# A change to a kernel

A Trainium2 kernel in Tile. Each change is traced through the code before it is run; then its result is given, and at the end why.

## The inputs

From the reference program:

~~~python
D_MODEL = 2048
BATCH = 1
SEQ = 256
DEPTH = 1
D_HEAD = 128
NSA_HEADS = 8
NSA_KV_GROUPS = 2
NSA_Q_PER_KV = NSA_HEADS // NSA_KV_GROUPS
SB_HEADS = 8
MIX_WIDTH = (NSA_HEADS + SB_HEADS) * D_HEAD
NSA_KV_WIDTH = NSA_KV_GROUPS * D_HEAD
IN_WIDTHS = (NSA_HEADS * D_HEAD,) + (NSA_KV_WIDTH,) * 6 + (NSA_HEADS * 3,) + (SB_HEADS * D_HEAD,) * 3
IN_COLS = sum(IN_WIDTHS)
CMP_LEN = 32
CMP_STRIDE = 16
SEL_LEN = 64
SEL_TOPK = 16
WINDOW = 512
Q_BLOCK = 128
T5_BUCKETS = 32
T5_MAX_DIST = 128
N_MEM = 256
MEM_HEADS = 4
MEM_HEAD_DIM = 128
PEER_N_KEYS = 128
PEER_N_EXPERTS = PEER_N_KEYS * PEER_N_KEYS
PEER_HEADS = 8
PEER_TOPK = 16
PEER_D_KEY = 256
PEER_TOK_BLOCK = 128
RMS_EPS = 1e-6
NEG_INF = -1e30
BIG = 1e9
kernel_name = 'hybrid_nsa_stickbreak_peer'
_drawn_inputs = setup_inputs
def setup_inputs(seed: int = 0) -> dict:
    key = jax.random.key(seed)
    ks = jax.random.split(key, 24)
    def nrm(k, shape, scale):
        return jax.random.normal(k, shape, jnp.float32) * scale
    def gain(k, shape):
        return 1.0 + 0.02 * jax.random.normal(k, shape, jnp.float32)
    L = DEPTH
    return {
        'x': nrm(ks[0], (BATCH, SEQ, D_MODEL), 1.0),
        'mem': nrm(ks[1], (BATCH, N_MEM, D_MODEL), 1.0),
        't5_table': nrm(ks[2], (T5_BUCKETS, NSA_HEADS), 0.2),
        'norm_mix': gain(ks[3], (L, D_MODEL)),
        'w_in': nrm(ks[4], (L, D_MODEL, IN_COLS), D_MODEL ** -0.5),
        'cmp_pos_k': nrm(ks[5], (L, CMP_LEN, D_HEAD), 0.02),
        'cmp_w1_k': nrm(ks[6], (L, CMP_LEN * D_HEAD, D_HEAD), (CMP_LEN * D_HEAD) ** -0.5),
        'cmp_w2_k': nrm(ks[7], (L, D_HEAD, D_HEAD), D_HEAD ** -0.5),
        'cmp_pos_v': nrm(ks[8], (L, CMP_LEN, D_HEAD), 0.02),
        'cmp_w1_v': nrm(ks[9], (L, CMP_LEN * D_HEAD, D_HEAD), (CMP_LEN * D_HEAD) ** -0.5),
        'cmp_w2_v': nrm(ks[10], (L, D_HEAD, D_HEAD), D_HEAD ** -0.5),
        'w_out': nrm(ks[11], (L, MIX_WIDTH, D_MODEL), MIX_WIDTH ** -0.5),
        'norm_mem_q': gain(ks[12], (L, D_MODEL)),
        'norm_mem_kv': gain(ks[13], (L, D_MODEL)),
        'w_mem_q': nrm(ks[14], (L, D_MODEL, MEM_HEADS * MEM_HEAD_DIM), D_MODEL ** -0.5),
        'w_mem_k': nrm(ks[15], (L, D_MODEL, MEM_HEADS * MEM_HEAD_DIM), D_MODEL ** -0.5),
        'w_mem_v': nrm(ks[16], (L, D_MODEL, MEM_HEADS * MEM_HEAD_DIM), D_MODEL ** -0.5),
        'w_mem_o': nrm(ks[17], (L, MEM_HEADS * MEM_HEAD_DIM, D_MODEL), (MEM_HEADS * MEM_HEAD_DIM) ** -0.5),
        'norm_ffn': gain(ks[18], (L, D_MODEL)),
        'peer_w_q': nrm(ks[19], (L, D_MODEL, PEER_HEADS * PEER_D_KEY), D_MODEL ** -0.5),
        'peer_sub_keys': nrm(ks[20], (L, PEER_HEADS, 2, PEER_N_KEYS, PEER_D_KEY // 2), (PEER_D_KEY // 2) ** -0.5),
        'peer_u': nrm(ks[21], (L, PEER_N_EXPERTS, D_MODEL), D_MODEL ** -0.5),
        'peer_v': nrm(ks[22], (L, PEER_N_EXPERTS, D_MODEL), (PEER_HEADS * PEER_TOPK) ** -0.5),
        'norm_final': gain(ks[23], (D_MODEL,)),
    }
def setup_inputs(seed=0):
    import zlib
    import numpy as np
    out = dict(_drawn_inputs(seed))
    spreads = {}
    factors = {'norm_mix': 5.058,
     'cmp_pos_k': 8.0,
     'cmp_pos_v': 8.0,
     'norm_mem_q': 8.0,
     'norm_mem_kv': 8.0,
     'norm_ffn': 54.727,
     'norm_final': 8.292}
    for name, (base, spread) in spreads.items():
        noise = np.random.default_rng([zlib.crc32(name.encode()), seed]).standard_normal(out[name].shape)
        drawn = base * np.exp(spread * noise) if base else spread * noise
        out[name] = __import__('jax').numpy.asarray(drawn.astype(out[name].dtype))
    for name, factor in factors.items():
        out[name] = (out[name] * factor).astype(out[name].dtype)
    return out
~~~

## The kernel

This version passes the check below. Parts that the changes do not touch are left out, as marked.

~~~python
import math
from contextlib import ExitStack
import numpy as np
import concourse.bass as bass
import concourse.tile as tile
from concourse import mybir
F32 = mybir.dt.float32
F32R = mybir.dt.float32r
U32 = mybir.dt.uint32
BF16 = mybir.dt.bfloat16
SYNC = mybir.DependencyInfo(mybir.DependencyClass.Sync, mybir.DependencyReason.DATA)
AF = mybir.ActivationFunctionType
ALU = mybir.AluOpType
AX = mybir.AxisListType
T = 256
D = 2048
KD = D // 128
# ... lines 18 to 24 left out
GROUP = 8
# ... lines 26 to 34 left out
class Layer:
# ... lines 36 to 40 left out
        t = self.st.tile([128, 4 * W], F32, tag="raw", name="raw", bufs=RAW)[:, :HALF]
# ... lines 42 to 45 left out
    def parts(self, raw, eng=None):
        nc = self.nc
        hi = self.st.tile([128, HALF], F32R, tag="hi", name="hi", bufs=HI)
        nc.scalar.activation(hi, raw, AF.Copy)
        lo = self.st.tile([128, HALF], F32R, tag="lo", name="lo", bufs=LO)
        self.last_lo = (eng or nc.vector).tensor_tensor(out=lo, in0=raw, in1=hi.bitcast(F32), op=ALU.subtract)
        return hi, lo
    def scaled(self, raw, val):
        nc = self.nc
        hi = self.st.tile([128, HALF], F32R, tag="hi", name="hi", bufs=HI)
        nc.scalar.activation(hi, raw, AF.Copy, scale=val)
        lo = self.st.tile([128, HALF], F32R, tag="lo", name="lo", bufs=LO)
        self.last_lo = nc.vector.scalar_tensor_tensor(lo, raw, val, hi.bitcast(F32), op0=ALU.mult, op1=ALU.subtract)
        return hi, lo
    def fm_mm(self, ps, hi, lo, pair, ks, first, last, m=128):
        mm = self.nc.tensor.matmul
        for n, k in enumerate(ks):
            mm(ps, hi[:, n * m:(n + 1) * m], pair[:, k, :], start=first and n == 0, stop=False)
# ... lines 64 to 75 left out
    def fm_block(self, tiles, pair, engs=(None, None)):
# ... lines 77 to 88 left out
    def join(self, ps, out):
        nc = self.nc
        nc.scalar.activation(out, ps[:, T:], AF.Copy)
        nc.vector.tensor_add(out, out, ps[:, :T])
    def acc(self, shape):
        return self.accp.tile(shape, F32, tag="acc", name="acc", bufs=3)
    def tm_block(self, tiles, pair, hook=None):
# ... lines 96 to 114 left out
    def make_pair(self, pair, k, src, g):
        nc = self.nc
        nc.scalar.activation(pair[:, k, :T], src, AF.Copy, scale=g)
# ... lines 118 to 134 left out
    def square_sum(self, src, ssq, first, pool):
# ... lines 136 to 139 left out
        if first:
# ... lines 141 to 144 left out
    def run(self):
        nc, tc, a = self.nc, self.tc, self.a
        with ExitStack() as top:
            enter = top.enter_context
            self.accs = ExitStack()
            self.accp = self.accs.enter_context(tc.tile_pool(name="accp", bufs=3, space=bass.MemoryType.PSUM))
            self.cst = enter(tc.tile_pool(name="cst", bufs=1))
            self.dram = enter(tc.tile_pool(name="dram", bufs=1, space=bass.MemoryType.DRAM))
            self.st = enter(tc.tile_pool(name="st", bufs=1))
            self.pb = enter(tc.tile_pool(name="pb", bufs=1))
# ... lines 155 to 158 left out
            self.gs = c.tile([128, 4, KD], F32, name="gs")
            self.rstd = c.tile([128, T], F32, name="rstd")
            self.rstd_c = c.tile([128, 2], F32, name="rstd_c")
            nc.gpsimd.dma_start(self.gs, a["gains"])
# ... lines 163 to 165 left out
            self.hres = self.dram.tile([128, KD, T], F32, name="hres")
# ... lines 167 to 172 left out
    def front(self):
        nc, tc, a = self.nc, self.tc, self.a
        with ExitStack() as es:
# ... lines 176 to 185 left out
            def mem_pair(q):
# ... lines 187 to 191 left out
                for k in range(2 * q, 2 * q + 2):
                    self.make_pair(pair, k, memT[:, k, :], self.gs[:, 1, k:k + 1])
# ... lines 194 to 197 left out
            for tb in range(2):
                nc.scalar.activation(vm[:, tb, :], p[tb], AF.Copy)
            xp = self.pb.tile([128, KD, 2 * T], F32R, tag="pairb", name="pair_x")
            ssq_m, ssq = ssq, fp.tile([128, T], F32, tag="half", name="ssq_x", bufs=2)
            xT = fp.tile([128, KD, T], F32, tag="big", name="xT")
            for b in range(4):
                xs = xT[:, b * 4:(b + 1) * 4, :]
                nc.sync.dma_start(xs, a["xT"][:, b * 4:(b + 1) * 4, :])
# ... lines 206 to 209 left out
                for n in range(4):
                    k = b * 4 + n
                    self.make_pair(xp, k, xs[:, n, :], self.gs[:, 0, k:k + 1])
                self.join(p, kmT[:, b, :])
                self.square_sum(xs, ssq, b == 0, fp)
# ... lines 215 to 233 left out
            def clear(n=1, after=None):
                for _ in range(min(n, len(todo))):
                    dst = todo.pop(0)
                    ins = nc.gpsimd.dma_start(dst, zero[:, :dst.shape[2]].unsqueeze(1).to_broadcast(list(dst.shape)))
                    tc.add_manual_dep(ins.ins, (after or self.last_lo).ins.name, SYNC, reason="not ahead of the loads")
# ... lines 239 to 260 left out
            for tb in range(2):
                nc.scalar.activation(vt[:, tb, :], p[tb], AF.Copy, scale=rstd_t[:, tb:tb + 1])
# ... lines 263 to 270 left out
            for cb in range(2):
                p = self.tm_block([a["w_vsb"][cb, q] for q in range(8)], xp)
                for tb in range(2):
                    nc.scalar.activation(v_sb[:, tb, cb * 512:(cb + 1) * 512], p[tb], AF.Copy,
                                         scale=rstd_t[:, tb:tb + 1])
# ... lines 276 to 294 left out
            hp = self.pb.tile([128, KD, 2 * T], F32R, tag="pairb", name="pair_h")
            for b in range(KD):
                p = self.fm_block(a["w_out"][b], op)
                t = fp.tile([128, T], F32, tag="half", name="half", bufs=2)
                nc.scalar.activation(t, p[:, T:], AF.Copy)
# ... lines 300 to 303 left out
                self.make_pair(hp, b, hT[:, b, :], self.gs[:, 2, b:b + 1])
# ... lines 305 to 308 left out
            scale = fp.tile([128, 2], F32, name="scale_q")
            self.rstd_columns(ssq, scale)
            nc.vector.tensor_scalar_mul(scale, scale, SCALE)
            neg = fp.tile([128, 2], F32, name="scale_n")
            nc.vector.tensor_scalar_mul(neg, scale, -1.0)
            om = fp.tile([128, 4, 2 * T], F32R, tag="om", name="pair_om")
            qms = []
            for h in range(4):
# ... lines 317 to 319 left out
                self.mem_head(h, qm, scale, neg, kmT, vm, om)
            ssq = self.rstd
            self.x3 = self.pb.tile([128, KD, 2 * T], F32R, tag="pairb", name="pair_f")
            for b2 in range(8):
                hi, lo = self.split(a["w_mem_o"][b2], nc.gpsimd if b2 % 2 else None)
                for n in range(2):
# ... lines 326 to 329 left out
                    self.make_pair(self.x3, b, hT[:, b, :], self.gs[:, 3, b:b + 1])
            for q in range(4):
                self.square_sum(hT[:, q * 4:(q + 1) * 4, :], ssq, q == 0, fp)
            for q in range(4):
                nc.gpsimd.dma_start(self.hres[:, q * 4:(q + 1) * 4, :], hT[:, q * 4:(q + 1) * 4, :])
# ... lines 335 to 337 left out
        for tb in range(2):
# ... lines 339 to 343 left out
    def bias_table(self):
# ... lines 345 to 358 left out
        for tb in range(2):
# ... lines 360 to 366 left out
        def turned():
            for tb in range(2):
                for h in range(0, 8, 2):
                    p = self.ps.tile([128, 2, T], F32, tag="lg", name="ps_turn", bufs=2)
                    nc.tensor.matmul(p, turn, rev[:, tb, h:h + 2, :], start=True, stop=True)
                    nc.scalar.activation(self.bias[:, tb, h:h + 2, :], p, AF.Copy)
# ... lines 373 to 415 left out
    def gates(self, xp):
# ... lines 417 to 419 left out
        hi = self.st.tile([128, HALF], F32R, tag="hi", name="wgh", bufs=HI)[:, :KD * 24]
        nc.scalar.activation(hi, src, AF.Copy)
# ... lines 422 to 424 left out
        self.fm_mm(p, hi, lo, xp, range(KD), True, True, m=24)
# ... lines 426 to 430 left out
        for tb in range(2):
# ... lines 432 to 449 left out
    def nsa(self, g, tb, qT, kv, vt, gates, op):
# ... lines 451 to 456 left out
        for n, name in enumerate(("k_slc", "k_win")):
# ... lines 458 to 468 left out
            for sb in range(tb + 1):
# ... lines 470 to 474 left out
                nc.scalar.activation(eT, pt, AF.Copy)
# ... lines 476 to 496 left out
        nc.scalar.activation(eT[:N_CMP], pt[:N_CMP], AF.Copy)
# ... lines 498 to 500 left out
    def out_pair(self, op, hs, tq, src):
        nc = self.nc
        hi = op[:, hs, tq]
        nc.scalar.activation(hi, src, AF.Copy)
        return nc.vector.tensor_tensor(out=op[:, hs, T + tq.start:T + tq.stop], in0=src, in1=hi.bitcast(F32),
                                       op=ALU.subtract)
    def stick(self, h, q, k, v_sb, sbm, tri, op):
        nc, fp, ps = self.nc, self.fp, self.ps
        pz = ps.tile([128, 512], F32, tag="lg", name="ps_z", bufs=2)
        nc.tensor.matmul(pz[:, :256], k[:, :128], q, start=True, stop=True)
        nc.tensor.matmul(pz[:, 256:384], k[:, 128:], q[:, 128:], start=True, stop=True)
        w = lambda tag: fp.tile([128, 384], F32, tag=tag, name=tag, bufs=2)
        z = w("z1")
        nc.vector.scalar_tensor_tensor(z, pz[:, :384], SCALE, sbm, op0=ALU.mult, op1=ALU.add)
        u = w("z2")
        nc.scalar.activation(u, z, AF.Abs)
        nc.scalar.activation(u, u, AF.Exp, scale=-1.0)
        nc.scalar.activation(u, u, AF.Ln, bias=1.0)
        sp = u
        nc.vector.scalar_tensor_tensor(sp, z, 0.0, u, op0=ALU.max, op1=ALU.add)
        pc = ps.tile([128, 512], F32, tag="lg", name="ps_c", bufs=2)
        nc.tensor.matmul(pc[:, :384], tri, sp, start=True, stop=False)
        nc.tensor.matmul(pc[:, 128:256], self.ones, sp[:, 256:384], start=False, stop=True)
        nc.vector.tensor_sub(z, z, pc[:, :384])
        nc.scalar.activation(z, z, AF.Exp)
        po = ps.tile([128, 512], F32, tag="po", name="ps_so", bufs=1)
        nc.tensor.matmul(po[:, :256], v_sb[:, 0, h * 128:(h + 1) * 128], z[:, :256], start=True, stop=False)
        nc.tensor.matmul(po[:, 128:256], v_sb[:, 1, h * 128:(h + 1) * 128], z[:, 256:384],
                         start=False, stop=True)
        return self.out_pair(op, 8 + h, slice(0, T), po[:, :256])
    def mem_head(self, h, qm, scale, neg, kmT, vm, om):
        nc, fp, ps = self.nc, self.fp, self.ps
        pl = ps.tile([128, 2, T], F32, tag="lg", name="ps_ml", bufs=2)
        for tb in range(2):
            nc.tensor.matmul(pl[:, tb, :], qm[:, tb * 128:(tb + 1) * 128], kmT[:, h, :], start=True, stop=True)
        m = fp.tile([128, 2], F32, tag="mm", name="mm", bufs=2)
        nc.vector.tensor_reduce(out=m, in_=pl, axis=AX.X, op=ALU.max)
        nc.vector.tensor_mul(m, m, neg)
        e = fp.tile([128, 2, T], F32, tag="l", name="em", bufs=2)
        z = fp.tile([128, 2], F32, tag="mz", name="mz", bufs=2)
        for tb in range(2):
            nc.scalar.activation(e[:, tb, :], pl[:, tb, :], AF.Exp, bias=m[:, tb:tb + 1], scale=scale[:, tb:tb + 1],
                                 accum_out=z[:, tb:tb + 1])
        nc.vector.reciprocal(z, z)
        for tb in range(2):
            nc.vector.tensor_scalar_mul(e[:, tb, :], e[:, tb, :], z[:, tb:tb + 1])
        pt = ps.tile([128, 512], F32, tag="tp", name="ps_mt", bufs=1)
        for mb in range(2):
            for tb in range(2):
                nc.tensor.transpose(pt[:, mb * 256 + tb * 128:mb * 256 + (tb + 1) * 128],
                                    e[:, tb, mb * 128:(mb + 1) * 128], self.ident)
        eT = fp.tile([128, 512], F32, tag="pT", name="eTm", bufs=2)
        nc.scalar.activation(eT, pt, AF.Copy)
        po = ps.tile([128, 512], F32, tag="po", name="ps_mo", bufs=1)
        for mb in range(2):
            nc.tensor.matmul(po[:, :256], vm[:, mb, h * 128:(h + 1) * 128], eT[:, mb * 256:(mb + 1) * 256],
                             start=mb == 0, stop=mb == 1)
        self.out_pair(om, h, slice(0, T), po[:, :256])
    def peer(self):
        nc, tc, a = self.nc, self.tc, self.a
        with ExitStack() as es:
            self.ba = ba = es.enter_context(tc.tile_pool(name="ba", bufs=1, reuse_waits="tile"))
            self.gw = es.enter_context(tc.tile_pool(name="gw", bufs=1, reuse_waits="tile"))
            self.buf = []
            self.total = [ba.tile([128, 128], F32, name="total%d" % tb) for tb in range(2)]
            self.place = [ba.tile([128, 128], U32, name="place%d" % tb) for tb in range(2)]
            token = ba.tile([128, 2], F32, name="token")
            nc.gpsimd.dma_start(token, a["token"])
            self.token = token
            self.listing = False
            puts = self.puts = []
            def some(n):
                for _ in range(n):
                    if puts:
                        puts.pop(0)()
            with ExitStack() as e2:
                ps = self.ps = e2.enter_context(tc.tile_pool(name="ups", bufs=2, reuse_waits="tile", space=bass.MemoryType.PSUM))
                pieces = []
                with tc.tile_pool(name="tk", bufs=1, reuse_waits="tile") as tk:
                    self.tk = tk
                    self.gate = [tk.tile([128, 128], F32, name="gate%d" % tb) for tb in range(2)]
                    self.spot = [tk.tile([128, 128], F32, name="spot%d" % tb) for tb in range(2)]
                    self.vt = [tk.tile([128, T], F32, name=n) for n in ("norm_v", "norm_t")]
                    self.vt2 = [tk.tile([128, 2], F32, name=n) for n in ("norm_v2", "norm_t2")]
                    self.rstd_columns(self.rstd, self.rstd_c, "sc", 2)
                    self.rstd_rows(self.rstd, self.rstd, "sc", 2)
                    i16 = self.i16 = self.iota[:, :16]
# ... lines 588 to 595 stand in the diff
                        nc.sync.dma_start(sk, a["subkeys"][:, 2 * h:2 * h + 2, :])
                        if 2 <= h < 6:
                            for _ in range(2):
                                self.hidden_tile(ba)
                        pq = []
                        for p2 in range(2):
                            q = tk.tile([128, T], F32, tag="q", name="q", bufs=4)
                            if (h, p2) == (7, 1):
                                p = self.whole_block(a["w_pq"][2 * h + p2], whole)
                                nc.scalar.activation(q, p, AF.Copy)
                                self.renew(whole)
                            else:
# ... lines 608 to 620 stand in the diff
                            pieces += self.topk_pieces(h, tb, pq, sk)
                    c = 0
# ... lines 623 to 629 stand in the diff
                self.bb = bb = es.enter_context(tc.tile_pool(name="bb", bufs=1, reuse_waits="tile"))
                for b in range(8):
                    self.hidden_tile(bb)
                cl = self.cl = es.enter_context(tc.tile_pool(name="cl", bufs=1, reuse_waits="tile"))
                self.before = cl.tile([128, 128], BF16, name="before")
                src = self.gw.tile([128, T], F32, tag="a", name="before_f", bufs=2)[:, :128]
                nc.gpsimd.dma_start(src, a["before"])
                nc.vector.tensor_copy(self.before, src)
                self.ones_b = cl.tile([128, 128], BF16, name="ones_b")
                nc.vector.memset(self.ones_b, 1.0)
                self.count = cl.tile([128, 2, 128], F32, name="count")
# ... lines 641 to 647 stand in the diff
                late, steps = [], []
# ... lines 649 to 655 stand in the diff
                        self.table_read(t, g)
                        done.setdefault(c + 1, []).append((g, t))
                    self.u_chunk(c, c >= first)
                    for g, t in done.pop(c, []):
                        d = self.buf[g // GROUP][:, g % GROUP:g % GROUP + 4, :T]
                        nc.vector.tensor_mul(d, d, t)
                        self.counts(g, g + 4)
                    some(4)
                    if c >= first and (c % 4 == 3 or c >= 124):
                        self.counts(c if c >= 124 else c - 3, c + 1)
                    c += 1
                    if part == 0 and c >= PARTS[0][1] and not early and not done:
                        steps, late = self.lists(0, ps, "sc", 2)
                        part = 1
                    if part == 1 and not late and len(self.sets) < 10:
                        ins = self.fetch(len(self.sets))
                        tc.add_manual_dep(ins.ins, self.last_lo.ins.name, SYNC, reason="beside its chunk")
                    if steps:
                        steps.pop(0)()
                    else:
                        for _ in range(4):
                            if late:
                                late.pop(0)()
                assert part == 1 and len(self.sets) == 10 and not late and not puts, (c, late, self.sets)
            self.accs.close()
            self.v_phase()
    def renew(self, whole):
        nc = self.nc
        for q in range(4):
            xs = slice(q * 4, q * 4 + 4)
            src = whole[:, xs, :]
            nc.scalar.activation(self.x3[:, xs, :T], src, AF.Copy)
            nc.vector.tensor_tensor(out=self.x3[:, xs, T:], in0=src, in1=self.x3[:, xs, :T].bitcast(F32),
                                    op=ALU.subtract)
    def hidden_tile(self, pool):
        t = pool.tile([128, GROUP, W], F32, tag="hb", name="hb", bufs=8)
        g = len(self.buf)
        self.nc.sync.dma_start(t[:, :, T:].bitcast(U32), self.a["number"][:, g * GROUP:(g + 1) * GROUP, :])
        self.buf.append(t)
    def table_read(self, dst, i, behind=None):
        n = dst.shape[1]
        ins = self.nc.gpsimd.dma_start(dst, self.by_key[:, i * T:(i + n) * T].rearrange("j (i t) -> j i t", t=T))
        for old in self.spread.values():
            for w in old:
                self.tc.add_manual_dep(ins.ins, w.ins.name, SYNC, reason="gates of the table")
        if behind is not None:
            self.tc.add_manual_dep(ins.ins, behind.ins.name, SYNC, reason="not before its chunk")
    def u_chunk(self, i, gated):
        nc, a = self.nc, self.a
        dst = self.buf[i // GROUP][:, i % GROUP, :T]
        p = self.fm_block(a["U"][i], self.x3)
        t = self.gw.tile([128, T], F32, tag="a", name="ut", bufs=2) if gated else dst
        self.join(p, t)
        nc.scalar.activation(t, t, AF.Gelu_apprx_tanh)
        if gated:
            nc.vector.tensor_mul(dst, dst, t)
    def counts(self, lo, hi):
        b, lo0 = lo // GROUP, lo // GROUP * GROUP
        for i in range(lo, hi, 2):
            n = min(2, hi - i)
            t = self.gw.tile([128, 2, T], BF16, tag="b", name="signs", bufs=2)[:, :n, :]
            self.nc.scalar.activation(t, self.buf[b][:, i - lo0:i - lo0 + n, :T], AF.Sign)
            self.nc.vector.tensor_reduce(out=self.count[:, :, i:i + n],
                                         in_=t.rearrange("p i (b t) -> p b i t", b=2),
                                         axis=AX.X, op=ALU.add, apply_absolute_value=True)
    def lists(self, part, pool, tag, bufs):
        nc, tc, cl = self.nc, self.tc, self.cl
        lo, hi = PARTS[part]
        n = hi - lo
        v = nc.vector
        cap, base = CAPS[part], BASE[part]
        t = lambda tag, k, dt=F32: cl.tile([128, k, n], dt, tag=tag, name=tag)
        c = self.count[:, :, lo:hi]
        both, f, ok = t("both", 1, BF16), t("f", 4, BF16), t("ok", 4)
        where = cl.tile([128, n], U32, tag="where", name="where")
        got = {}
        def flags():
            x = self.gw.tile([128, T], F32, tag="a", name="pairs", bufs=2)[:, :n].unsqueeze(1)
            v.tensor_mul(x[:, 0], c[:, 0], c[:, 1])
            for j in range(2):
                v.scalar_tensor_tensor(ok[:, j], x[:, 0], 0.0, c[:, j], op0=ALU.is_equal, op1=ALU.mult)
            v.tensor_scalar(f[:, 0:2], ok[:, 0:2], 1.0, None, op0=ALU.is_equal)
            v.tensor_scalar(f[:, 2:4], ok[:, 0:2], 2.0, None, op0=ALU.is_ge)
            v.tensor_scalar(both[:, 0], x[:, 0], 0.0, None, op0=ALU.is_gt)
        def totals(src, k):
            p = pool.tile([128, 4, 128], F32, tag=tag, name="ps_tot", bufs=bufs)
            for j in range(k):
                nc.tensor.matmul(p[:n, j, :], src[:, j, :], self.ones_b, start=True, stop=True)
            got["tot"] = tot = cl.tile([128, 4, 128], BF16, tag="tot", name="tot")
            nc.vector.tensor_copy(tot[:n, :k], p[:n, :k])
        def ranks(src, k):
            tot = got["tot"]
            p = got["p"] = pool.tile([128, 4, 128], F32, tag=tag, name="ps_rank", bufs=bufs)
            for j in range(k):
                nc.tensor.matmul(p[:, j, :n], self.before, src[:, j, :], start=True, stop=False)
                nc.tensor.matmul(p[:, j, :n], tot[:n, j, :], self.before[:n, :n], start=False, stop=True)
        def place():
            p = got["p"]
            for j in range(4):
                v.scalar_tensor_tensor(ok[:, j], p[:, j, :n], float(cap[j] * 128), f[:, j], op0=ALU.is_lt, op1=ALU.mult)
            v.tensor_sub(f, f, ok)
            for j in range(4):
                v.scalar_tensor_tensor(ok[:, j], p[:, j, :n], float(base[j] - BIG), ok[:, j], op0=ALU.add, op1=ALU.mult)
            for j in range(4):
                v.tensor_add(both[:, 0], both[:, 0], f[:, j])
        def spots():
            p = got["p"]
            limit = float(cap[ALL] * 128)
            x = self.gw.tile([128, T], F32, tag="a", name="spots", bufs=2)[:, :n].unsqueeze(1)
            v.tensor_scalar(x[:, 0], p[:, 0, :n], limit, ROWS[part] - limit - base[ALL], op0=ALU.is_ge, op1=ALU.mult)
            v.scalar_tensor_tensor(x[:, 0], p[:, 0, :n], float(base[ALL] - BIG), x[:, 0], op0=ALU.add, op1=ALU.add)
            v.tensor_mul(x[:, 0], x[:, 0], both[:, 0])
            for j in range(4):
                v.tensor_add(x[:, 0], x[:, 0], ok[:, j])
            v.tensor_scalar(x[:, 0], x[:, 0], float(BIG), None, op0=ALU.add)
            v.tensor_copy(where, x[:, 0])
            v.tensor_reduce(out=self.over[:, part:part + 1], in_=both[:, 0], axis=AX.X, op=ALU.add)
        steps = [flags, lambda: totals(f, 4), lambda: ranks(f, 4), place, lambda: totals(both, 1),
                 lambda: ranks(both, 1), spots]
        def write(i):
            ins = nc.gpsimd.indirect_dma_start(
                out=self.rows[part], out_offset=bass.IndirectOffsetOnAxis(ap=where[:, i - lo:i - lo + 1], axis=0),
                in_=self.buf[i // GROUP][:, i % GROUP, :], in_offset=None,
                bounds_check=ROWS[part] + n * 128 - 1, oob_is_err=False)
            tc.declare_no_dep(ins.ins, group="rows%d" % part, reason="rows of their own")
            tc.add_to_no_dep_group("rows%d" % part, ins.ins)
            self.written[part].append(ins)
            return ins
        return steps, [(lambda i=i: write(i)) for i in range(lo, hi)]
    def topk_pieces(self, h, tb, pq, sk):
        nc, tk = self.nc, self.tk
        st = {}
        w = lambda shape, tag, dt=F32, bufs=2: tk.tile(shape, dt, tag=tag, name=tag, bufs=bufs)
        def best16(src, n, val, idx):
            nc.vector.max(out=val[:, 0:8], in_=src)
            nc.vector.max_index(out=idx[:, 0:8], in_max=val[:, 0:8], in_values=src)
            rest = w([128, 256], "rest")
            nc.vector.match_replace(out=rest[:, :n], in_to_replace=val[:, 0:8], in_values=src, imm_value=-3.0e38)
            nc.vector.max(out=val[:, 8:16], in_=rest[:, :n])
            nc.vector.max_index(out=idx[:, 8:16], in_max=val[:, 8:16], in_values=rest[:, :n])
# ... lines 796 to 802 stand in the diff
            else:
                nc.scalar.activation(st["s"][:, 0, :], p[:, 0, :], AF.Copy, scale=self.rstd_c[:, tb:tb + 1])
                nc.scalar.activation(st["s"][:, 1, :], p[:, 1, :], AF.Copy)
            st["v"] = w([128, 2, 16], "v")
            st["i"] = w([128, 2, 16], "i", U32)
            for n in range(2):
                best16(st["s"][:, n, :], 128, st["v"][:, n, :], st["i"][:, n, :])
        def pairs():
            v = st["v"]
            cand = w([128, 16, 16], "cand")
            nc.vector.tensor_tensor(out=cand, in0=v[:, 0, :].unsqueeze(2).to_broadcast([128, 16, 16]),
                                    in1=v[:, 1, :].unsqueeze(1).to_broadcast([128, 16, 16]), op=ALU.add)
            st["bs"] = w([128, 16], "bs")
            st["bi"] = w([128, 16], "bi", U32)
            best16(cand.rearrange("p a b -> p (a b)"), 256, st["bs"], st["bi"])
        def gate():
            bs = st["bs"]
            m = w([128, 1], "bm")
            nc.vector.tensor_scalar_mul(m, bs[:, 0:1], -1.0)
            e = self.gate[tb][:, h * 16:(h + 1) * 16]
            z = w([128, 1], "bz")
            nc.scalar.activation(e, bs, AF.Exp, bias=m, accum_out=z)
            nc.vector.reciprocal(z, z)
            nc.vector.tensor_scalar_mul(e, e, z)
            st["f"] = f = w([128, 2, 16], "if")
            nc.vector.tensor_copy(f, st["i"])
            ab = w([128, 2, 16], "ab", U32)
            nc.vector.tensor_scalar(ab[:, 0, :], st["bi"], 4, None, op0=ALU.logical_shift_right)
            nc.vector.tensor_scalar(ab[:, 1, :], st["bi"], 15, None, op0=ALU.bitwise_and)
            st["abf"] = w([128, 2, 16], "abf")
            nc.vector.tensor_copy(st["abf"], ab)
        def ids():
            key = w([128, 2, 16], "key")
            for n in range(2):
                eq = w([128, 16, 16], "eq")
                nc.vector.tensor_tensor(out=eq, in0=st["abf"][:, n, :].unsqueeze(2).to_broadcast([128, 16, 16]),
                                        in1=self.i16.unsqueeze(1).to_broadcast([128, 16, 16]), op=ALU.is_equal)
                nc.vector.tensor_tensor(out=eq, in0=eq, in1=st["f"][:, n, :].unsqueeze(1).to_broadcast([128, 16, 16]),
                                        op=ALU.mult)
                nc.vector.tensor_reduce(out=key[:, n], in_=eq, axis=AX.X, op=ALU.add)
            nc.vector.scalar_tensor_tensor(key[:, 0], key[:, 1], 128.0, key[:, 0], op0=ALU.mult, op1=ALU.add)
            hs = slice(h * 16, (h + 1) * 16)
            nc.vector.tensor_scalar(self.spot[tb][:, hs], key[:, 0], float(T), self.token[:, tb:tb + 1],
                                    op0=ALU.mult, op1=ALU.add)
            nc.vector.tensor_copy(self.place[tb][:, hs], self.spot[tb][:, hs])
        def sums():
            hs = slice(h * 16, (h + 1) * 16)
            n = h * 16
            if h == 0:
                nc.vector.tensor_copy(self.total[tb][:, hs], self.gate[tb][:, hs])
            else:
                d = w([128, 16 * 112], "dup", bufs=1)[:, :16 * n].rearrange("p (a b) -> p a b", b=n)
                nc.vector.tensor_tensor(out=d, in0=self.spot[tb][:, hs].unsqueeze(2).to_broadcast([128, 16, n]),
                                        in1=self.spot[tb][:, :n].unsqueeze(1).to_broadcast([128, 16, n]),
                                        op=ALU.is_equal)
                nc.vector.tensor_tensor(out=d, in0=d, in1=self.gate[tb][:, :n].unsqueeze(1).to_broadcast([128, 16, n]),
                                        op=ALU.mult)
                t = w([128, 16], "dsum")
                nc.vector.tensor_reduce(out=t, in_=d, axis=AX.X, op=ALU.add)
                nc.vector.tensor_add(self.total[tb][:, hs], t, self.gate[tb][:, hs])
            self.puts.extend((lambda s=s: self.put_gate(h, tb, s)) for s in range(h * 16, (h + 1) * 16))
        def first():
            keys()
        def second():
            pairs()
            gate()
        def third():
            ids()
            sums()
        return [first, second, third]
    def put_gate(self, h, tb, s):
        tc = self.tc
        ins = self.nc.gpsimd.indirect_dma_start(
            out=self.table, out_offset=bass.IndirectOffsetOnAxis(ap=self.place[tb][:, s:s + 1], axis=0),
            in_=self.total[tb][:, s:s + 1], in_offset=None, bounds_check=128 * 128 * T - 1, oob_is_err=False)
        tc.declare_no_dep(ins.ins, group="gates", reason="places of their own, or ordered by hand")
        tc.add_to_no_dep_group("gates", ins.ins)
        for w in self.spread.get((h - 1, tb), []):
            tc.add_manual_dep(ins.ins, w.ins.name, SYNC, reason="the same place")
        self.spread.setdefault((h, tb), []).append(ins)
# ... lines 883 to 902 left out
    def after(self, ins, part):
        assert len(self.written[part]) == PARTS[part][1] - PARTS[part][0]
        for w in self.written[part]:
            self.tc.add_manual_dep(ins.ins, w.ins.name, SYNC, reason="rows of the lists")
# ... lines 907 to 909 left out
    def fetch(self, i):
        nc = self.nc
        part, cls, k = self.seq[i]
        if (part, cls) not in self.index:
            t = self.cl.tile([128, CAPS[part][cls]], U32, name="index%d%d" % (part, cls))
            ins = nc.gpsimd.dma_start(t.unsqueeze(2), self.listed(part, cls)[:, :, T:T + 1].bitcast(U32))
            self.after(ins, part)
            self.index[part, cls] = t
        raw = self.homes[i].tile([128, GROUP * W], F32, tag="hb", name="vrows", bufs=8)[:, :D]
        ins = nc.gpsimd.indirect_dma_start(
# ... lines 920 to 923 left out
        return ins
    def v_phase(self):
        nc, tc, a = self.nc, self.tc, self.a
        fin = self.pb.tile([128, 4, D], F32, tag="pairb", name="fin")
# ... lines 928 to 931 left out
        with ExitStack() as es:
# ... lines 933 to 939 left out
            def products(tb, hf, passes, last=False):
                first = not started[tb][hf]
                for n, (h, v) in enumerate(passes):
                    for q in range(2):
                        mm(out[tb][hf * 2 + q], h, v[:, q * 512:(q + 1) * 512], start=first and n == 0,
# ... lines 945 to 948 left out
            def hidden_pair(src, into=None):
                n = src.shape[-1]
                hh, hl = (t[:, :n] for t in into or pair())
                nc.scalar.activation(hh, src, AF.Copy)
                nc.vector.tensor_tensor(out=hl, in0=src, in1=hh.bitcast(F32), op=ALU.subtract)
                return hh, hl
            def begin(first, n):
                t = self.st.tile([128, 4 * W], F32, tag="raw", name="listed", bufs=RAW)
                units = []
                for j in range(n):
                    part, cls, k = self.seq[first + j]
                    listed = t[:, j * W:(j + 1) * W]
                    ins = nc.sync.dma_start(listed, self.listed(part, cls)[:, k, :])
                    self.after(ins, part)
                    raw = self.sets.pop(first + j)
# ... lines 964 to 990 left out
            def run(upto, beside=[], steps=[], split=None):
                while at[0] < self.ends[upto]:
                    first, n = self.bundles[at[0]]
                    while ahead[0] < min(len(self.seq), first + (12 if first < 40 else 16)):
                        if self.seq[ahead[0]][0] == 1:
                            while beside:
                                beside.pop(0)()
                        self.fetch(ahead[0])
                        ahead[0] += 1
                    units = opened.pop(at[0], None) or begin(first, n)
                    for hf in range(2):
                        if hf and at[0] + 1 < self.ends[upto]:
                            opened[at[0] + 1] = begin(*self.bundles[at[0] + 1])
                        for unit in units:
# ... lines 1005 to 1010 left out
                            elif beside:
                                ins = beside.pop(0)()
                                tc.add_manual_dep(ins.ins, self.last_lo.ins.name, SYNC, reason="beside a block")
                    at[0] += 1
            bank(0)
            nc.gpsimd.dma_start(res, self.hres)
# ... lines 1017 to 1059 left out
            def finish(tb, y):
                for q in (3, 0, 1, 2):
                    cs = slice(q * 512, (q + 1) * 512)
                    if q == 3:
                        nc.scalar.activation(og[tb][:, cs], og[tb][:, cs], AF.Copy, scale=y)
# ... lines 1065 to 1078 left out
    def rest(self, hidden_pair, products, into):
        nc, tc, a, cl = self.nc, self.tc, self.a, self.cl
        V2 = a["V"].rearrange("e (n d) -> (e n) d", n=2)
        t, raw = (self.st.tile([128, 4 * W], F32, tag="raw", name="rest_raw", bufs=RAW) for _ in range(2))
        raw = raw[:, :HALF]
        highs = self.st.tile([128, HALF], F32R, tag="hi", name="rest_hi", bufs=HI)
        lows = self.st.tile([128, HALF], F32R, tag="lo", name="rest_lo", bufs=LO)
        count = nc.values_load(self.flag[0:1, 0:1], min_val=0, max_val=16384)
        with tc.If(count > 0):
            order = raw[:, :128]
            for part, (lo, hi) in enumerate(PARTS):
# ... lines 1090 to 1097 left out
                for j in range(n):
                    nc.vector.memset(t[:, :W], 0.0)
                    ins = nc.gpsimd.indirect_dma_start(
# ... lines 1101 to 1106 left out
                    for hf in range(2):
# ... lines 1108 to 1115 left out
                        nc.scalar.activation(highs, raw, AF.Copy)
# ... lines 1117 to 1196 left out
~~~

## The check

Each version is built for the chip and then run in the instruction-level simulator with its race detector on. The run must end, and the outputs must be finite and agree with the reference within bounds. A version can fail by a data race, a semaphore race, a deadlock, NaN or inf, wrong values, a read of memory that it has not written, or a refusal by the build. The simulator fills memory that was never written with NaN and refuses most reads of bytes that still belong to an earlier tile. Tile gives a tile its slot at its first write; tiles of one tag take their slots in the order in which the code first writes them, while other ready work may be reordered; a deadlock over slots is found when the kernel is built.

## Change 1, to the kernel above

~~~diff
--- before.py
+++ after.py
@@ -588,8 +588,7 @@
                     whole = tk.tile([128, KD, T], F32, name="whole")
                     for q in range(4):
                         xs = slice(q * 4, q * 4 + 4)
-                        x32 = self.x3[:, xs, :].bitcast(F32)
-                        nc.gpsimd.tensor_add(whole[:, xs, :], x32[:, :, :T], x32[:, :, T:])
+                        nc.gpsimd.dma_start(whole[:, xs, :], self.hres[:, xs, :])
                     normed = 0
                     for h in range(8):
                         sk = tk.tile([128, 2, 128], F32, tag="sk", name="sk", bufs=2)
@@ -608,13 +607,17 @@
                                 p = self.fm_block(a["w_pq"][2 * h + p2], self.x3)
                                 self.join(p, q)
                             pq.append(q)
+                            if 2 * h + p2 in (5, 7, 9, 11):
+                                for k in range(4 * h - 8 + 2 * p2 - 2, 4 * h - 8 + 2 * p2 + 2):
+                                    nc.scalar.activation(whole[:, k, :], whole[:, k, :], AF.Copy,
+                                                         scale=self.gs[:, 3, k:k + 1])
                             if 2 * h + p2 in (7, 9, 11, 13):
                                 xs = slice(normed, normed + 4)
                                 nc.vector.tensor_tensor(out=whole[:, xs, :], in0=whole[:, xs, :],
                                                         in1=self.rstd.unsqueeze(1).to_broadcast([128, 4, T]),
                                                         op=ALU.mult)
                                 normed += 4
-                            elif 2 * h + p2 in (2, 4, 5, 6, 8, 10):
+                            elif 2 * h + p2 in (4, 6, 8):
                                 pieces.pop(0)()
                             some(4)
                         for tb in range(2):
@@ -623,7 +626,7 @@
                     while pieces:
                         self.u_chunk(c, False)
                         c += 1
-                        if c > 1:
+                        if c > 1 and c % 5:
                             pieces.pop(0)()
                         some(4)
                     assert c <= 8 * GROUP, c
@@ -641,7 +644,7 @@
                 self.over = cl.tile([128, 2], F32, name="over")
                 self.plan()
                 end = c + (len(puts) + 3) // 4
-                first = (end + 20 + GROUP - 1) // GROUP * GROUP
+                first = (end + 16 + GROUP - 1) // GROUP * GROUP
                 early = list(range(0, first, 4))
                 done = {}
                 part = 0
@@ -649,7 +652,7 @@
                 while c < 128:
                     if c % GROUP == 3 and c + 5 >= first and c + 5 < 128:
                         self.table_read(self.buf[(c + 5) // GROUP][:, :, :T], c + 5, self.last_lo)
-                    if c >= end + 9 and early:
+                    if c >= end + 5 and early:
                         g = early.pop(0)
                         t = self.st.tile([128, 4 * W], F32, tag="raw", name="gates", bufs=RAW)
                         t = t[:, :4 * T].rearrange("p (i t) -> p i t", t=T)
@@ -796,7 +799,8 @@
         def keys():
             p = self.ps.tile([128, 2, 128], F32, tag="sc", name="ps_s")
             for n in range(2):
-                nc.tensor.matmul(p[:, n, :], pq[n][:, tb * 128:(tb + 1) * 128], sk[:, n, :], start=True, stop=True)
+                ins = nc.tensor.matmul(p[:, n, :], pq[n][:, tb * 128:(tb + 1) * 128], sk[:, n, :], start=True, stop=True)
+                self.tc.add_manual_dep(ins.ins, self.last_lo.ins.name, SYNC, reason="beside its block")
             st["s"] = w([128, 2, 128], "s")
             if h < 7:
                 nc.scalar.activation(st["s"], p, AF.Copy, scale=self.rstd_c[:, tb:tb + 1])
~~~

### Trace

1. Hunks in order.
 - (a) `whole` (tk, [128,16,256] F32) is filled by four `nc.gpsimd.dma_start` loads from `self.hres` instead of Pool adds of the `x3` halves.
 - (b) ScalarE scaling of `whole[:, k, :]` by `self.gs[:, 3, k:k + 1]` is added at 2h+p2 in (5, 7, 9, 11). Pops inside the head loop go from (2, 4, 5, 6, 8, 10) to (4, 6, 8).
 - (c) The chunk loop pops only if `c > 1 and c % 5`.
 - (d) `first` uses `end + 16` instead of `end + 20`.
 - (e) Early table reads start at `end + 5` instead of `end + 9`.
 - (f) Each `keys` matmul (PSUM tag "sc", operands from tags "q" and "sk") gets a Sync edge from `self.last_lo`.

2. Is the value in `whole` the same? `front` builds `x3` with `make_pair(self.x3, b, hT[:, b, :], self.gs[:, 3, b:b + 1])`, so hi+lo is hT times the gain. `hres` receives all four quarters of `hT` through `nc.gpsimd.dma_start(self.hres[...], hT[...])`. The new load brings hT, and (b) supplies the gain. The two DMAs share a queue, and the Trainium skill's DMA page says that a queue alone does not order a DMA behind the one whose bytes it reads. `hres` is a tile of the `dram` pool, however, so the read-after-write is tracked and gets a semaphore wait. No race is visible here.

3. The gain ranges start at 4h-8+2p2-2.
 - Index 5 (h=2, p2=1) gives k = 0..3.
 - Index 7 gives 4..7, index 9 gives 8..11, index 11 gives 12..15.
 Each k is scaled once. The rstd products at 7, 9, 11 and 13 take 0..3, 4..7, 8..11 and 12..15, all before `whole_block` at index 15. ScalarE may take a [128,1] pointer scale and write SBUF in place. `gs` was loaded in `run`. Values and operands are sound.

4. Counts. Each (h, tb) gives three pieces, 48 in all. Before: 6 popped in the head loop, 42 left, c ends at 43. After: 3 popped, 45 left. Pops for c = 2..N number N-1-floor(N/5): N=56 gives 44, N=57 gives 45. So c ends at 57, and `assert c <= 8 * GROUP` (64) holds.

5. Which piece is popped when? Order per head is first(tb0), second, third, first(tb1), second, third. The pops at 4, 6 and 8 take pieces 0, 1 and 2, all of (h=0, tb=0). Piece 3, `keys` of (0, 1), is popped in the chunk loop. At c=1 nothing is popped; after `u_chunk(1)` c is 2 and piece 3 is popped. Before the change it was the fourth pop, at index 6.

6. Slots of tag "q": `bufs=4`, one tile per block. q of index 4 (h=2, p2=0) takes the slot of q of index 0 (h=0, p2=0). That tile is read by `pq[n][:, tb * 128:(tb + 1) * 128]` for both tb, so it is free only after `keys` (0, 1). Tag "sk" with `bufs=2` has the same relation: sk of h=2 needs both readers of sk of h=0. The code writes q4 before it writes `keys` (0, 1) in both versions. Does that already deadlock the passing code? No: the `keys` matmul there had only q0, q1, sk0 and an "sc" bank as inputs, so it was ready work that could be placed ahead of the blocked join. PSUM "sc" and the "s" buffers wait on earlier pieces and, for "sc", on the norms computed before the head loop.

7. What does the new edge do to that freedom? `keys` now adds `add_manual_dep(ins.ins, self.last_lo.ins.name, SYNC)`, with `last_lo` as it stands when the piece is traced. `parts` sets it at every split. For `keys` (0, 1) this is a lo of U chunk 1, after all the w_pq blocks. The body of `fm_block` is left out; even if only the weight blocks set `last_lo`, it would be a lo of block 14 or 15.

8. Can that lo be made while q4 waits? Run it forward.
 - Block 4 finishes its matmuls in an `acc` bank (`bufs=3`). Its `join(p, q)` begins by writing q4, which waits for `keys` (0, 1).
 - Blocks 5 and 6 fill the other two `acc` banks; their joins write q5 and q6, first written behind q4 in the same tag.
 - Block 7 has no `acc` bank, so its matmuls cannot start and its hi and lo tiles stay held.
 - Later splits go on only until tags "hi" and "lo" run out.

9. Could HI and LO be large enough to reach the target? Their values are left out, so bound them. A block is 16 k of 128 columns, 2048 floats; half tiles are HALF = 1024 floats, 4 KiB each (`[:, :HALF]` of a 4*W row, with W above T=256). Two halves per block: from block 7 to block 14 alone is 16 lo and 16 hi tiles, 64 KiB each, 128 KiB together; to U chunk 1 it is more. Beside them stand `x3` at 16*512*4 = 32 KiB, `whole` at 16 KiB, and eight "hb" tiles at over 8 KiB each, at least 64 KiB. The sum is 240 KiB before anything else, over the 208 KiB usable per partition by the Trainium skill's SBUF page. So the slots cannot reach that far, and the lo named by the edge is never produced.

10. The cycle closes: `keys` (0, 1) waits for a late lo; that lo waits for a "lo" slot; the slot waits for block 7's matmuls; they wait for an `acc` bank; the bank waits for block 4's join; the join waits for q4's slot; that waits for `keys` (0, 1). No schedule breaks it, since each link is a data edge, a slot or the manual edge.

11. Does piece 0 suffer too? It is popped at index 4, after block 4's splits and before block 5, so its edge names a lo of block 4. That lo needs no q4 slot, so piece 0 passes. The first blocked piece is piece 3.

12. Remaining hunks. (d) and (e) change the offsets from `end` at which gated chunks and early table reads start. `table_read` takes manual edges from every gate write in `self.spread`, which covers the reads if `puts` has drained by `end`. The closing assert on fetched sets depends on PARTS and `plan`, both left out. The Python asserts run in tracing, but no printed line shows one failing.

13. Weighing: the load from `hres`, the gains and the counts are sound. The edge in `keys`, with pops moved behind the head loop, ties the release of q0 and sk0 to work that itself needs those slots. That is certain on every schedule and is found when slots are assigned, before any simulation. The forecast is a deadlock over slots; the residual doubt is the unseen block body and asserts.

Verdict before the run: it deadlocks (chance of passing: 6 in 100).

### Result

The version deadlocked.

~~~text
DeadlockException: Deadlock detected!
Tile fin_14368 (needed by I-14377, InstDMACopy from kernel.py::1021) is waiting for a slot of tag 'pairb' of pool 'pb' (bufs=1); all of that tag's slots are held by pair_f_4574.
Tile sk_5150 (needed by I-5151, InstDMACopy from kernel.py::595) is waiting for a slot of tag 'sk' (without tag= or offset=, a tile's tag is its name) of pool 'tk' (bufs=2); all of that tag's slots are held by sk_4954, sk_5052.
Tile q_5156 (needed by I-5202, InstActivation from kernel.py::91) is waiting for a slot of tag 'q' (without tag= or offset=, a tile's tag is its name) of pool 'tk' (bufs=4); all of that tag's slots are held by q_4956, q_5004, q_5054, q_5102.
Tile acc_5353 (needed by I-5360, InstMatmult from kernel.py::63) is waiting for a slot of tag 'acc' (without tag= or offset=, a tile's tag is its name) of pool 'accp' (bufs=3); all of that tag's slots are held by acc_5157, acc_5224, acc_5282.
Tile hi_5437 (needed by I-5438, InstActivation from kernel.py::49) is waiting for a slot of tag 'hi' (without tag= or offset=, a tile's tag is its name) of pool 'st' (bufs=3); all of that tag's slots are held by hi_5356, hi_5378, hi_5415.
Tile raw_5579 (needed by I-5580, InstDMACopy from kernel.py::42) is waiting for a slot of tag 'raw' (without tag= or offset=, a tile's tag is its name) of pool 'st' (bufs=4); all of that tag's slots are held by raw_5435, raw_5486, raw_5508, raw_5557.
If the tiles on a line above must be live at the same time, raise bufs= for their tag or give some of them another tag.
  line 1197, in kernel: with tile.TileContext(nc, schedule_with_timeline_sim=True) as tc:
~~~

## Trying a fix

Step 10 found this cycle: sk_5150 and q_5156 are head 2's, acc_5353 is block 7's, and hi_5437 and raw_5579 queue behind it. The edge may stay only where no later block needs the q and sk slots: heads 6 and 7.

~~~diff
--- before.py
+++ after.py
@@ -801,5 +801,6 @@
             for n in range(2):
                 ins = nc.tensor.matmul(p[:, n, :], pq[n][:, tb * 128:(tb + 1) * 128], sk[:, n, :], start=True, stop=True)
-                self.tc.add_manual_dep(ins.ins, self.last_lo.ins.name, SYNC, reason="beside its block")
+                if h > 5:
+                    self.tc.add_manual_dep(ins.ins, self.last_lo.ins.name, SYNC, reason="beside its block")
             st["s"] = w([128, 2, 128], "s")
             if h < 7:
~~~

Keys of heads 0 to 5 can again release q and sk before later blocks. Heads 6 and 7 are the last users of both tags, so their edges name work that needs none of their slots. Recounting gives c = 57, 24 puts left, end = 63 and first = 80; early reads start at 68, all as before the change. The residual risk is a fault in left-out lines or in the new loads of whole. Chance of passing: 86 in 100.

The patched version passed the check.

The run confirms that the edge can stay for heads 6 and 7; it was no run on a chip. The patch cures the fault and gives up the edge on 12 of the 16 `keys` pieces. The "only" of the try is too strict: by step 11 the edge of `keys` (0, 0) names a lo of block 4, which can be made before q4 has a slot, so that edge closes no cycle. No run shown tried that. Another place is `bufs=` of q and sk, at a cost in space. The forecast says "all as before the change": only first = 80 and the start at 68 are. Before, c was 43, with 64 puts left and end = 59.

## Why change 1 failed

A slot is free only after the last reader of its tile, so that reader may not wait for work that itself stands behind the slot. The held slots that the message lists show this rule. The small `bufs` of q and sk also stand in the passing kernel. There `keys` had no edge on `last_lo`, so it could be placed ahead of the blocked join although the code writes it later.

On a chip. The build stops while the instructions are being ordered, so no program exists and nothing reaches a chip.

The trace in hindsight. The forecast was right, and by the real cause. Steps 5 to 8 decided it. One link of step 10 is off: it has the awaited lo wait for a "lo" slot, while the message names no lo tile and reports a wait for a "hi" slot; the lo of that split is computed from that hi. The cycle closes all the same.

Recounted: 45 pieces left, c ending at 57, gain ranges 0..3 to 12..15, and the 240 KiB sum all hold. The message gives two of the open depths, hi with 3 slots and raw with 4, but not that of lo. The 3 slots of hi alone stop the splits, so the bound of step 9 was not needed. That step rested on a value of HALF from left-out lines, and step 8 on the left-out body of `fm_block`.

The doubt of step 12 about the closing assert was settled by the failing build: the tile `fin` is made in `v_phase`, which is called after that assert, so tracing got past it. Whether the table reads with the new offsets give right values was settled only by the patched version, which keeps those hunks and passes the check.

To carry over. When an edge on the most recent instruction is added to a deferred reader, find where the reader is popped, and check that the instruction it then names can run while the reader's own input slots are still held.
